# A change to a kernel

A Trainium2 kernel in raw Bass. Each change is traced through the code before it is run; then its result is given, and at the end why.

## The inputs

From the reference program:

~~~python
D_MODEL = 1024
BATCH = 1
SEQ = 512
DEPTH = 2
MIX_WIDTH = D_MODEL
PLE_DIM = 256
QBLOCK = 128
EPS = 1e-6
W_A = MIX_WIDTH // 4
POOL_WINDOWS = (2, 4, 8, 16)
N_POOL_GROUPS = 4
POOL_GC = W_A // N_POOL_GROUPS
W_B = MIX_WIDTH - W_A
DV_B = 128
H_B = W_B // DV_B
DK_B = DV_B // 2
B_ROT = DK_B // 4
ROPE_THETA = 500000.0
W_C = MIX_WIDTH // 2
DV_C = 128
H_C = W_C // DV_C
D_NOPE = 128
D_ROPE = 64
DQK_C = D_NOPE + D_ROPE
Q_LORA = 256
KV_LORA = 128
MLA_THETA = 10000.0
W_D = MIX_WIDTH - W_C
DK_D = 128
DV_D = 128
H_D = W_D // DV_D
CONV_K = 4
CHUNK = 64
CONV_CH = H_D * (2 * DK_D + DV_D)
EVEN_WIDTHS = (W_A, W_A, 2 * H_B * DK_B, 2 * H_B * DK_B, H_B * DV_B, W_B)
ODD_WIDTHS = (Q_LORA, KV_LORA, D_ROPE, W_C, CONV_CH, H_D, H_D, W_D)
N_MIXERS = 2
N_META = 16
BLOCK = 128
NEG_INF = -1e30
FOX_HEADS = 16
FOX_HEAD_DIM = D_MODEL // FOX_HEADS
FOX_IN = 3 * D_MODEL + FOX_HEADS
FOX_FORGET_BIAS = 2.0
HG_HEADS = 8
HG_KEY_DIM = 128
HG_VAL_DIM = D_MODEL // HG_HEADS
TOP_K = 2
def setup_inputs(seed=0):
    out = dict(first_inputs(seed))
    for name, value in second_inputs(seed + 1).items():
        if name != "x":
            out[name + "_2"] = value
    return out
def setup_inputs(seed=0):
    import zlib
    import numpy as np
    out = dict(_drawn_inputs(seed))
    spreads = {}
    factors = {'ev_pool_scale': 7.374,
     'ev_q_norm': 5.483,
     'ev_k_norm': 5.06,
     'ev_subln': 4.211,
     'od_q_a_norm': 8.0,
     'od_kv_a_norm': 8.0,
     'od_q_norm': 8.0,
     'od_k_norm': 8.0,
     'od_a_log': 2.766,
     'od_o_norm': 7.001,
     'meta_tokens_2': 3.446,
     'fox_norm_2': 6.846,
     'fox_b_f_2': 4.09,
     'fox_q_norm_2': 6.543,
     'fox_k_norm_2': 8.0,
     'hg_norm_2': 5.93,
     'hg_b_f_2': 29.049,
     'hg_lb_logits_2': 4.099,
     'hg_o_norm_2': 8.0,
     'moe_norm_2': 3.715,
     'moe_b_grp_2': 8.0,
     'moe_b_rt_2': 5.928}
    for name, (base, spread) in spreads.items():
        noise = np.random.default_rng([zlib.crc32(name.encode()), seed]).standard_normal(out[name].shape)
        drawn = base * np.exp(spread * noise) if base else spread * noise
        out[name] = jnp.asarray(drawn.astype(out[name].dtype))
    for name, factor in factors.items():
        out[name] = (out[name] * factor).astype(out[name].dtype)
    return out
~~~

## The kernel

This version passes the check below. Parts that the changes do not touch are left out, as marked.

~~~python
import math
import concourse.bass as bass
import numpy as np
from concourse import mybir
from contextlib import ExitStack
F32 = mybir.dt.float32
I32 = mybir.dt.int32
ALU = mybir.AluOpType
ACT = mybir.ActivationFunctionType
AX = mybir.AxisListType
P = 128
D = 1024
KD = D // P
SEQ, META = 512, 16
TOKENS = SEQ + META
EPS = 1e-6
TILES = [(0, META)] + [(META + P * i, P) for i in range(SEQ // P)]
NT = [(P * i, P) for i in range(4)] + [(SEQ, TOKENS - SEQ)]
XT = [1, 2, 3, 4]
ALLT = [0, 1, 2, 3, 4]
# ... lines 21 to 24 left out
DQK = DNOPE + DROPE
HD = 4
FH, FD = 16, 64
HG = 8
NEXP, GROUPS, EPG, DFF = 32, 4, 8, 512
ROWS = 64
OVER = 16
SLOTS = (NEXP + OVER) * ROWS
def host_constants():
# ... lines 34 to 38 left out
    c["future"] = np.where(i[None, :] <= i[:, None], 0.0, -NEG)
    c["tail_future"] = np.where((i[:, None] % 32 < 16) & (i[None, 0:16] > i[:, None] % 32), -NEG, 0.0)
    c["upto"] = (i[:, None] <= i[None, :])
    c["before"] = (i[:, None] < i[None, :])
    j = np.arange(32)
    pairs = lambda b: (j[:, None] // (2 * b) == j[None, :] // (2 * b)) & (j[:, None] // b % 2 == 0) & (j[None, :] // b % 2 == 1)
    c["masks"] = np.tile(np.concatenate([pairs(1 << n) for n in range(5)] + [np.eye(32)], 1), (4, 1))
    c["later"] = np.where(i[None, :] >= i[:, None], 0.0, NEG)
# ... lines 47 to 52 stand in the diff
    start = np.ones(TOKENS); start[[a for a, _ in TILES]] = 0
    c["carry"] = np.tile(start, (P, 1))
    t = np.arange(SEQ)
    c["pool"] = np.concatenate([np.repeat((1.0 / np.minimum(t + 1, w))[None], 64, 0) for w in (2, 4)] + [np.repeat((1.0 / np.minimum(t + 1, w))[None], 64, 0) for w in (8, 16)], 0).reshape(2, P, SEQ).transpose(1, 0, 2).reshape(P, 2 * SEQ)
    at, out = {}, []
    n = 0
    for k, v in c.items():
        at[k] = (n, v.shape[1])
# ... lines 61 to 63 left out
class Signal:
    def __init__(self, sem):
        self.sem, self.base, self.count = sem, 0, 0
    def up(self, step=1):
        self.count += step
        return self.sem, step
    def at(self, n):
        return self.sem, self.base + n
    def last(self):
        return self.at(self.count)
class Program:
    def __init__(self, nc, ctx, a, const_at):
        self.nc, self.ctx, self.a, self.const_at = nc, ctx, a, const_at
        self.signals = {}
        sb = lambda name, shape, dt=F32: ctx.enter_context(nc.sbuf_tensor(name, shape, dt))
        self.ring = sb("weight_ring", [P, 4, 4096])
        self.hT = sb("hidden_T", [P, KD, TOKENS])
        self.h = sb("hidden", [P, 5, D])
# ... lines 82 to 88 stand in the diff
        self.stop = 0
        self.chunks, self.slots, self.turns, self.earlier = [], [], [], []
        self.fed = 0
# ... lines 92 to 97 left out
    def sig(self, *names):
        out = []
        for n in names:
            if n not in self.signals:
                self.signals[n] = Signal(self.sem(n))
            s = self.signals[n]
            s.base += s.count
            s.count = 0
            out.append(s)
        return out if len(out) > 1 else out[0]
    def c(self, name):
        a, w = self.const_at[name]
        return self.const[:, a:a + w]
    def gain(self, n):
        return self.gains[:, n * KD:(n + 1) * KD]
    def take(self, *shape):
        n = int(np.prod(shape))
        ap = self.arena[:, self.top:self.top + n]
        self.top += n
        assert self.top <= self.arena_cols, (self.top, self.arena_cols)
        if len(shape) == 2:
            ap = ap.rearrange("p (a b) -> p a b", a=shape[0])
        if len(shape) == 3:
            ap = ap.rearrange("p (a b c) -> p a b c", a=shape[0], b=shape[1])
        return ap
    def plan(self, src, kchunks, width, slot=None):
        n = len(self.chunks)
        slot = n % 4 if slot is None else slot
        earlier = [i for i in range(n) if self.slots[i] == slot]
# ... lines 127 to 131 left out
    def weights(self, n):
# ... lines 133 to 138 left out
    def feed(self, sp, upto):
        upto = min(upto, len(self.chunks))
        while self.fed < upto:
            n = self.fed
            src, k, w = self.chunks[n]
# ... lines 144 to 151 left out
    loaded, angled, sined, chain, zeroed = g.sig("inputs_loaded", "angles_ready", "sines_ready", "vector_step", "padding_zeroed")
# ... lines 153 to 213 left out
def inverse_root(g, pool, out, sums, scale, chain, done, times=None):
# ... lines 215 to 223 left out
def stage_norm(g, tiles, gain, ring_upto, keep=None, ahead=None):
# ... lines 225 to 227 left out
    squared, rooted, scaled, transposed, moved, chain = g.sig("rows_squared", "norm_ready", "rows_scaled", "rows_transposed", "transposed_moved", "gpsimd_step")
    sq = g.take(2, D)
    rows = keep if keep is not None else g.take(2, D)
    nrows = 5 if keep is not None else 2
    ss, rs = g.take(5), g.take(5)
    normed = gain is not None
    with nc.Block() as block:
# ... lines 235 to 259 left out
        def _(dve):
# ... lines 261 to 267 left out
            for i, t in enumerate(tiles):
                a, n = TILES[t]
                for half in range(2):
                    dve.wait_ge(*transposed.at(i + 1))
                    src = g.psum[:, 2 * (i % 2) + half, :].rearrange("p (c n) -> p c n", c=4)[:, :, 0:n]
# ... lines 273 to 285 left out
        def _(pe):
            for i, t in enumerate(tiles):
# ... lines 288 to 292 left out
                for c in range(KD):
                    src = rows[0:n, i % nrows, c * P:(c + 1) * P] if normed else g.h[0:n, t, c * P:(c + 1) * P]
                    last = nc.tensor.transpose(g.psum[:, 2 * (i % 2) + c // 4, (c % 4) * P:(c % 4) * P + n], src, g.c("identity")[0:n, 0:n])
                last.then_inc(*transposed.up())
    g.top = mark
def products(nc, out, left, right):
    for i, (l, r) in enumerate(zip(left, right)):
        last = nc.tensor.matmul(out, l, r, start=i == 0, stop=i == len(left) - 1)
    return last
def rows_by_weights(g, pe, out, t, chunk, kchunks=KD, src=None):
    a, n = TILES[t]
    src = g.hT if src is None else src
# ... lines 305 to 311 left out
def stage_out(g, tiles, chunks, ring_upto, src=None):
    nc = g.nc
    mark = g.top
    ready, added, padded, parted, gathered = g.sig("product_ready", "residual_added", "padding_zeroed", "parts_placed", "parts_ready")
    if 0 in tiles:
        few, part = g.take(KD, 32), g.take(2, P)
    whole = [t for t in tiles if t]
    units = []
    for half in range(2):
# ... lines 321 to 342 left out
                        last = nc.tensor.matmul(g.psum[0:META, u % 4, j * P:(j + 1) * P], g.c("identity")[:, 32 * j:32 * j + META], part[:, half, :], start=True, stop=True)
# ... lines 344 to 373 left out
def stage_ple(g, layer, chunks, proj_chunk, ring_upto):
    nc = g.nc
    mark = g.top
    p_in, ready, gated, multiplied, added, proj_ready = g.sig("ple_input_loaded", "product_ready", "gate_ready", "gate_applied", "residual_added", "ple_product_ready")
# ... lines 378 to 427 left out
def stage_even_in(g, chunks, ring_upto):
    nc = g.nc
    ready, freed_a, freed_v, squared, summed, normed, rotated, transposed, placed, chain, gchain, gains_in, rooted = g.sig(
# ... lines 431 to 441 left out
    lv, pair = g.take(4, 64), g.take(2, 64)
    gain = g.take(2, 64)
    sq, qn = g.take(2, 384), g.take(2, 384)
    ss = g.take(2, 6)
# ... lines 446 to 468 left out
                    last = nc.tensor.transpose(g.psum[:, 6 + i % 2, j * P:(j + 1) * P], qn[:, i % 2, j * P:(j + 1) * P], g.c("identity"))
# ... lines 470 to 602 left out
        self.loaded, self.zeroed, self.pooled, self.mixed, self.chain, self.done = g.sig(
            "pool_weights_loaded", "padding_zeroed", "pooled", "pool_product_ready", "gpsimd_step", "pool_gated")
        self.wp = g.take(2, P)
        self.scale = g.take(2)
# ... lines 607 to 620 left out
        g, nc, s, chain, pooled = self.g, self.g.nc, self.s, self.chain, self.pooled
# ... lines 622 to 644 left out
    def products(self, pe):
        pe.wait_ge(*self.loaded.at(96))
        for n in range(2):
            pe.wait_ge(*self.pooled.at(n + 1))
            products(self.g.nc, self.g.psum[:, 5 + 2 * n, :], [self.wp[:, n, :]], [self.s[:, n, 0, 16:]]).then_inc(*self.mixed.up())
# ... lines 650 to 658 left out
    scored, peaked, expd, inverted, combined, turned, placed, mixed, taken, squared, rooted, rows_ready, rows_turned, rows_placed, chain, gchain, gated = g.sig(
        "scores_ready", "row_peaks", "exponentials", "totals_inverted", "maps_combined", "heads_transposed", "heads_placed", "mixed_ready", "mixed_taken",
        "heads_squared", "norm_ready", "rows_scaled", "rows_transposed", "rows_placed", "vector_step", "gpsimd_step", "gates_scaled")
    strip = g.small[:, 512:1024]
    peak, total, inv, coef = g.take(3, 2), g.take(3, 2), g.take(6, 2), g.take(3)
    sc, aT = g.take(3, 2, SEQ), g.take(2, SEQ)
# ... lines 665 to 687 left out
                    last = nc.tensor.transpose(g.psum[:, 4, k * P:(k + 1) * P], sc[:, j % 3, 0, k * P:(k + 1) * P], g.c("identity"))
# ... lines 689 to 700 left out
                    last = nc.tensor.transpose(g.psum[:, 7, c * P:(c + 1) * P], o[:, t % 2, (3 * half + c) * P:(3 * half + c + 1) * P], g.c("identity"))
# ... lines 702 to 775 left out
            def take(j):
                t, h = jobs[j]
                dve.wait_ge(*mixed.at(j + 1))
                if h == 0 and t >= 2:
                    dve.wait_ge(*rows_turned.at(2 * (t - 1)))
                v.tensor_scalar(o[:, t % 2, h * DVB:(h + 1) * DVB], mix_slot(j), inv[:, j % 6, 0:1], None, ALU.mult).then_inc(*taken.up())
# ... lines 782 to 809 left out
    up = [g.plan(g.a["od_w_uq"][0], 2, HC * DQK), g.plan(g.a["od_w_ukv"][0], 1, 1024)]
# ... lines 811 to 813 left out
    chunks, up, out = plans
# ... lines 815 to 821 left out
    keep = g.top
# ... lines 823 to 836 left out
    ready, freed_a, freed_v, zeroed, taps_in, convd, silud, chain = g.sig(
        "product_ready", "bank_read_by_scalar", "bank_read_by_vector", "padding_zeroed", "layer_vectors_loaded", "channels_convolved", "channels_activated", "vector_step")
    gates_in, exp_in, exps, logs, betas, gated, cumd, cum_read, decayed, squared, summed, rooted, gchain = g.sig(
        "gains_loaded", "exp_inputs", "gate_exps", "log_gates", "betas_ready", "decays_ready", "gates_cumulated", "exponents_ready",
        "decays_exped", "heads_squared", "heads_summed", "norm_ready", "gpsimd_step")
    taps = g.take(12, 4)
    acc = g.take(2, SEQ)
    sq = g.take(2, SEQ)
# ... lines 845 to 864 left out
    ones = g.c("upto")[:, P - 1:P]
# ... lines 866 to 1016 left out
    loaded, squared, rooted, scaled, transposed, moved, gchain = g.sig("gains_loaded", "rows_squared", "norm_ready", "rows_scaled", "rows_transposed", "transposed_moved", "gpsimd_step")
    gain = g.take(3)
    junk, rows = g.take(4, 384), g.take(4, 384)
    ss = g.take(8)
# ... lines 1021 to 1028 left out
                    last = nc.tensor.transpose(g.psum[:, t % 2, c * P:(c + 1) * P], rows[:, t, c * P:(c + 1) * P], g.c("identity"))
# ... lines 1030 to 1062 left out
    ready, copied, values_out, squared, summed, rooted, normed, rotated, transposed, placed, chain, gchain, gains_in = g.sig(
        "product_ready", "heads_copied", "values_copied", "heads_squared", "heads_summed", "norm_ready", "heads_normed",
        "heads_rotated", "heads_transposed", "heads_placed", "vector_step", "gpsimd_step", "gains_loaded")
    gain = [g.small[:, 320:512], g.take(DQK)]
    b = g.hT[:, 0:4, 0:2 * DQK].rearrange("p a (h d) -> p a h d", h=2)
    sq = g.take(2, 2, DQK)
    ss = g.take(4, 2)
# ... lines 1070 to 1079 left out
                    nc.tensor.transpose(g.psum[:, 4 + i % 2, j * P:(j + 1) * P], b[:, i % 4, j, 0:128], g.c("identity"))
                    last = nc.tensor.transpose(g.psum[0:64, 4 + i % 2, 256 + j * P:256 + (j + 1) * P], b[:, i % 4, j, 128:DQK], g.c("identity"))
# ... lines 1082 to 1170 left out
    scored, peaked, expd, turned, placed, mixed, rows_turned, rows_placed, chain, taken = g.sig(
        "scores_ready", "row_peaks", "probabilities", "heads_transposed", "heads_placed",
        "mixed_ready", "rows_transposed", "rows_placed", "vector_step", "mixed_taken")
# ... lines 1174 to 1191 left out
                nc.tensor.matmul(bank[:, t * P:cw(t)], g.c("identity"), g.c("causal"), start=False, stop=True).then_inc(*scored.up())
# ... lines 1193 to 1198 left out
                    last = nc.tensor.transpose(g.psum[:, 2 + j % 2, k * P:(k + 1) * P], pr[:, j % 2, k * P:(k + 1) * P], g.c("identity"))
# ... lines 1200 to 1211 left out
                    last = nc.tensor.transpose(g.psum[:, 6 + t % 2, c * P:(c + 1) * P], o[:, t % 2, c * P:(c + 1) * P], g.c("identity"))
# ... lines 1213 to 1257 left out
            def take(j):
                t, h = jobs[j]
                dve.wait_ge(*mixed.at(j + 1))
                if h == 0 and t >= 2:
                    if t - 1 > 0:
                        dve.wait_ge(*rows_turned.at(t - 1))
                s = total[:, j % 2:j % 2 + 1]
                v.reciprocal(s, s).then_inc(*chain.up())
                dve.wait_ge(*chain.last())
                v.scalar_tensor_tensor(o[:, t % 2, h * P:(h + 1) * P], g.psum[:, 4 + j % 2, 0:P], s, g.o_cgate[:, t, h * P:(h + 1) * P], ALU.mult, ALU.mult).then_inc(*taken.up())
# ... lines 1268 to 1286 left out
    level_prod, t_prod, u_prod, xs, ts, us, lows, placed, zeroed, chain, gchain = g.sig(
        "level_product", "inverse_product", "inverse_T_product", "reduced", "inverse", "inverse_T", "scan_product", "diagonals_placed",
        "padding_zeroed", "vector_step", "gpsimd_step")
    gains_in, gated, keys_by_state, queries_by_state, rests, solved, news, upds, state = g.sig(
        "gains_loaded", "gate_applied", "scores_ready", "product_ready", "scan_step", "mixed_ready", "mixed_taken", "updates_ready", "state_ready")
    mixed, started, outs, squared, rooted, normed, rows_turned, rows_placed = g.sig(
        "outputs_ready", "outputs_placed", "output_rows_ready", "heads_squared", "norm_ready", "heads_normed", "rows_transposed", "rows_placed")
# ... lines 1294 to 1707 left out
def stage_fox_in(g, forget, chunks, ring_upto):
    nc = g.nc
    ready, freed_a, freed_v, squared, summed, rooted, normed, transposed, placed, chain, gchain, gains_in = g.sig(
        "product_ready", "bank_read_by_scalar", "bank_read_by_vector", "heads_squared", "heads_summed", "norm_ready", "heads_normed",
        "heads_transposed", "heads_placed", "vector_step", "gpsimd_step", "gains_loaded")
    logits, gate, achain, cum_ready, cum_stored, padded, scaled_gain = g.sig(
# ... lines 1714 to 1720 left out
    sq, qn = g.take(2, 512), g.take(2, 512)
    ss = g.take(2, 8)
# ... lines 1723 to 1725 left out
    x, y, ones = (g.take(TOKENS)[0:FH, :] for _ in range(3))
# ... lines 1727 to 1740 left out
    with nc.Block() as block:
        @block.tensor
        def _(pe):
            def turn(i):
# ... lines 1745 to 1796 left out
        def _(act):
            def place(i):
# ... lines 1799 to 1802 left out
                if t == 4:
                    n = dst.shape[2] - SEQ
                    src = g.psum[:, 6 + i % 2, 0:P].rearrange("p (h n) -> p h n", h=4)[:, :, 0:n]
                else:
                    src = g.psum[:, 6 + i % 2, :].rearrange("p (h n) -> p h n", h=4)
# ... lines 1808 to 1871 left out
def stage_fox_attention(g):
# ... lines 1873 to 1888 left out
    with nc.Block() as block:
        @block.tensor
        def _(pe):
# ... lines 1892 to 1913 left out
            def turn(j):
# ... lines 1915 to 1998 left out
        def _(dve):
# ... lines 2000 to 2031 left out
            def evict(j):
                kind, p, t = jobs[j]
                if kind == "tail" and p == TAILS - 1:
                    dve.wait_ge(*mixed.at(j + 1))
                    v.tensor_copy(g.hT[:, :, SEQ:], g.psum[:, 6, 0:P].rearrange("p (c n) -> p c n", c=KD)).then_inc(*evicted.up())
                if kind == "pair" and t == 3:
                    dve.wait_ge(*mixed.at(j + 1))
                    v.tensor_copy(g.hT[:, p, 0:SEQ], g.psum[:, 6 + p % 2, :]).then_inc(*evicted.up())
# ... lines 2040 to 2044 left out
                if 1 <= j < N + 1:
                    invert(j - 1)
                if j >= 5:
                    evict(j - 5)
# ... lines 2049 to 2068 stand in the diff
        self.w = g.take(KD, GROUPS + NEXP)
        self.bias = g.take(GROUPS + NEXP)
        self.loaded = g.sig("router_loaded")
    def load(self, sp):
        w, bias, a, n = self.w, self.bias, self.a, self.layer
        sp.dma_start(w[:, :, 0:GROUPS], a["moe_w_grp_2"][n].rearrange("(k p) n -> p k n", p=P), allow_slow_non_contiguous=True).then_inc(*self.loaded.up(16))
        sp.dma_start(w[:, :, GROUPS:], a["moe_w_rt_2"][n].rearrange("(k p) n -> p k n", p=P)).then_inc(*self.loaded.up(16))
        sp.dma_start(bias[:, 0:GROUPS], a["moe_b_grp_2"][n:n + 1].to_broadcast([P, GROUPS])).then_inc(*self.loaded.up(16))
        sp.dma_start(bias[:, GROUPS:], a["moe_b_rt_2"][n:n + 1].to_broadcast([P, NEXP])).then_inc(*self.loaded.up(16))
def moe_layer(g, layer, ring_upto):
    g.top = 0
    keep = g.take(5, D)
# ... lines 2081 to 2084 left out
    weights = ExpertWeights(g, layer)
    router = Router(g, layer)
    tiles = XT if layer else ALLT
    stage_route(g, tiles, g.gain(4 + layer), keep, router, weights, gw, dest, over)
    stage_experts(g, layer, over, weights)
    g.top = 5 * D + 64
    stage_combine(g, tiles, gw, dest, ring_upto)
    g.top = 0
def stage_route(g, tiles, gain, keep, router, weights, gw, dest, over):
    nc = g.nc
    mark = g.top
# ... lines 2096 to 2109 stand in the diff
    pick = g.take(T, NEXP)
    el, e2 = g.take(T, EPG), g.take(T, EPG)
# ... lines 2112 to 2120 stand in the diff
    bc = lambda ap, n: ap.unsqueeze(2).to_broadcast([P, T, n])
    row = lambda ap, n: ap.unsqueeze(1).to_broadcast([P, T, n])
# ... lines 2123 to 2136 stand in the diff
                n = TILES[tiles[i]][1]
                pe.wait_ge(*scaled.at(i + 1))
                if i >= 2:
                    pe.wait_ge(*moved.at(2 * (i - 1)))
                for c in range(KD):
                    last = nc.tensor.transpose(g.psum[:, 2 * (i % 2) + c // 4, (c % 4) * P:(c % 4) * P + n], keep[0:n, i, c * P:(c + 1) * P], g.c("identity")[0:n, 0:n])
                last.then_inc(*transposed.up())
# ... lines 2144 to 2150 stand in the diff
            if lo_t == 0:
                turn(2)
                route(1)
                turn(3)
                route(0)
                route(2)
                turn(4)
            else:
                route(0)
                turn(2)
                route(1)
# ... lines 2162 to 2180 stand in the diff
                    square(i + 2)
# ... lines 2182 to 2187 stand in the diff
            nc.scalar.activation(ex, ex, ACT.Exp).then_inc(*gate_exp.up())
        @block.gpsimd
        def _(pool):
            for i, t in enumerate(tiles):
                n = TILES[t][1]
                pool.wait_ge(*(squared_v if i % 2 else squared).at(i // 2 + 1))
                inverse_root(g, pool, rs[0:n, i:i + 1], ss[0:n, i:i + 1], 1.0 / D, pchain, rooted)
            pool.wait_ge(*g.x_rows_zeroed.at(32))
            pool.wait_ge(*placed.at(1))
            for k in range(2):
                for i, t in enumerate(tiles):
                    n = TILES[t][1]
                    nc.gpsimd.indirect_dma_start(out=g.a["x_rows"], out_offset=bass.IndirectOffsetOnAxis(ap=dest[0:n, k, t:t + 1], axis=0),
                                                 in_=keep[0:n, i, :], in_offset=None).then_inc(*sent.up(16))
            pool.wait_ge(*sent.last())
        @block.vector
        def _(dve):
            v = nc.vector
            TT, TS, STT = v.tensor_tensor, v.tensor_scalar, v.scalar_tensor_tensor
            def step():
                dve.wait_ge(*chain.last())
            def first(onehot, values, peak, n):
                TT(onehot, values, bc(peak, n), ALU.is_equal).then_inc(*chain.up())
# ... lines 2211 to 2215 left out
                TT(onehot, row(g.c("iota")[:, 0:n], n), bc(idx, n), ALU.is_equal).then_inc(*chain.up())
                step()
            def move(i):
                a, n = TILES[tiles[i]]
                for half in range(2):
                    dve.wait_ge(*transposed.at(i + 1))
                    src = g.psum[:, 2 * (i % 2) + half, :].rearrange("p (c n) -> p c n", c=4)[:, :, 0:n]
                    TT(g.hT[:, 4 * half:4 * half + 4, a:a + n], src, gain[:, 4 * half:4 * half + 4].unsqueeze(2).to_broadcast([P, 4, n]), ALU.mult).then_inc(*moved.up())
            for i in range(1, T, 2):
# ... lines 2225 to 2237 stand in the diff
            v.tensor_reduce(gm, G, AX.X, ALU.max).then_inc(*chain.up())
            step()
            TT(gs, G, bc(gm, GROUPS), ALU.subtract).then_inc(*gated.up())
            first(goh, G, gm, GROUPS)
# ... lines 2242 to 2247 left out
            TT(grid(pick), grid(L[:, :, GROUPS:]), groups, ALU.mult).then_inc(*chain.up())
            step()
            v.tensor_reduce(el, pick.rearrange("p t (g e) -> p t e g", g=GROUPS), AX.X, ALU.add).then_inc(*chain.up())
# ... lines 2251 to 2257 left out
            step()
            first(o2, e2, m2, EPG)
            TT(ex, m2, m1, ALU.subtract).then_inc(*gated.up())
# ... lines 2261 to 2272 stand in the diff
            step()
            v.tensor_reduce(ovb, bg, AX.X, ALU.add).then_inc(*chain.up())
            v.tensor_reduce(rank, t1, AX.X, ALU.add).then_inc(*chain.up())
# ... lines 2276 to 2278 left out
            TT(obase, inc, ovb, ALU.subtract).then_inc(*chain.up())
            step()
            TS(obase, obase, float(ROWS), float(NEXP * ROWS - ROWS), ALU.mult, ALU.add).then_inc(*chain.up())
            step()
            TT(t1, OH, experts(obase), ALU.mult).then_inc(*chain.up())
# ... lines 2284 to 2286 left out
            TT(hi, hi, lo, ALU.subtract).then_inc(*chain.up())
            step()
            STT(hi, rank, float(ROWS), hi, ALU.is_ge, ALU.mult).then_inc(*chain.up())
            TT(lo, lo, rank, ALU.add).then_inc(*chain.up())
            step()
            TT(lo, lo, hi, ALU.add).then_inc(*chain.up())
# ... lines 2293 to 2313 left out
def stage_experts(g, layer, over, weights):
# ... lines 2315 to 2318 left out
    x_in, x_turned, x_placed, up_ready, hid, silu, h_turned, h_placed, dn_ready, y_placed, y_free0, y_free1 = g.sig(*names)
    up_in, dn_in, y_free = weights.up_in, weights.down_in, (y_free0, y_free1)
    gain = g.gain(4 + layer)
    up, down = weights.up, weights.down
# ... lines 2323 to 2326 left out
    aT = g.hT[:, 7, 0:256].rearrange("p (j r) -> p j r", j=2)
    y = [g.take(512), g.take(512)]
    xr, yr = g.a["x_rows"], g.a["y_rows"]
    PAIRS = NEXP // 2
    def load_rows(sp, blk, rows):
        return sp.dma_start(x[0:rows, :, :], xr[bass.ds(blk * ROWS, rows)].rearrange("r (a c) -> r a c", a=2))
    def tensor_rows():
        for c in range(KD):
            last = nc.tensor.transpose(g.psum[:, c // 4, (c % 4) * P:(c % 4 + 1) * P], x[:, c // 4, (c % 4) * P:(c % 4 + 1) * P], g.c("identity"))
        return last
    def place_rows():
# ... lines 2338 to 2345 stand in the diff
        return last
    def tensor_hidden():
# ... lines 2348 to 2357 stand in the diff
        a = eng.dma_start(rows[:, 0:512], y[n][0:64, :])
        b = eng.dma_start(rows[:, 512:], y[n][64:128, :])
        return a, b
    with nc.Block() as block:
# ... lines 2362 to 2392 stand in the diff
                for n in range(2):
                    act.wait_ge(up_ready.sem, 2 * i + (up_ready.base + n + 1))
                    nc.scalar.activation(s, g.psum[:, 2 + n, 0:256], ACT.Silu).then_inc(silu.sem, 1)
                    act.wait_ge(h_turned.sem, 2 * i + (h_turned.base + n + 1))
                    nc.scalar.activation(aT.rearrange("p j r -> p (j r)"), g.psum[:, 4, 0:256], ACT.Copy).then_inc(h_placed.sem, 1)
                    act.wait_ge(y_placed.sem, 2 * i + (y_placed.base + n + 1))
                    for ins in store(act, 2 * i + n, n):
                        ins.then_inc(y_free[n].sem, 16)
            for n in range(2):
                act.wait_ge(y_free[n].sem, y_free[n].base + 1 + 32 * PAIRS)
        @block.vector
        def _(dve):
            for n in range(2):
                nc.vector.memset(y[n], 0.0).then_inc(y_free[n].sem, 1)
            with dve.Fori(0, PAIRS) as i:
                dve.wait_ge(x_turned.sem, i + (x_turned.base + 1))
                place_rows().then_inc(x_placed.sem, 1)
                for n in range(2):
                    dve.wait_ge(silu.sem, 2 * i + (silu.base + n + 1))
                    nc.vector.tensor_tensor(act_, s, g.psum[:, 2 + n, 256:512], ALU.mult).then_inc(hid.sem, 1)
# ... lines 2413 to 2420 stand in the diff
    for sig in y_free:
        sig.count = 1 + 32 * PAIRS
    if not g.over_sems:
        g.over_sems = [g.sem("over_" + n) for n in ("done", "rows", "up", "down", "rows_T", "rows_placed", "up_ready", "silu", "gated", "hidden_T", "hidden_placed", "down_ready", "placed", "stored")]
    done, rows_l, up_l, down_l, rT, rp, ur, si, ga, hT_, hp, dr, pl, st = g.over_sems
    with nc.Block() as block:
        def each(eng, body):
            count = eng.value_load(over[0:1, OVER:OVER + 1], min_val=0, max_val=OVER)
# ... lines 2429 to 2433 left out
        def _(sp):
            def body(j):
                e = sp.value_load(over[0:1, bass.ds(j, 1)], min_val=0, max_val=NEXP - 1)
                sp.wait_ge(done, j + 1)
                load_rows(sp, j + NEXP, ROWS).then_inc(rows_l, 16)
                for half in range(2):
                    weights.load_up(sp, e, 0, half).then_inc(up_l, 16)
                weights.load_down(sp, e, 0).then_inc(down_l, 16)
            each(sp, body)
        @block.tensor
        def _(pe):
            def body(j):
                pe.wait_ge(rows_l, 16 * j + 16)
# ... lines 2447 to 2459 stand in the diff
            def body(j):
                act.wait_ge(ur, j + 1)
                nc.scalar.activation(s, g.psum[:, 2, 0:256], ACT.Silu).then_inc(si, 1)
                act.wait_ge(hT_, j + 1)
                nc.scalar.activation(aT.rearrange("p j r -> p (j r)"), g.psum[:, 4, 0:256], ACT.Copy).then_inc(hp, 1)
                act.wait_ge(pl, j + 1)
                for ins in store(act, j + NEXP, 0):
# ... lines 2467 to 2471 left out
        def _(dve):
            nc.vector.memset(y[0], 0.0).then_inc(done, 1)
            def body(j):
# ... lines 2475 to 2478 left out
                dve.wait_ge(dr, j + 1)
# ... lines 2480 to 2533 left out
def stage_hg(g, chunks, out):
    nc = g.nc
    ready, freed, vfreed, loaded, bound, exps, sig, kept, logs, chain, cumd = g.sig(
# ... lines 2537 to 2541 left out
    kturned, kplaced, upds, state, outs, squared, rooted, gchain, normed, gated, fin, moved, activated = g.sig(
# ... lines 2543 to 2563 left out
    halves = lambda ap, n: ap.rearrange("p (g two b) -> p g two b", two=2, b=1 << n)
# ... lines 2565 to 2594 left out
    with nc.Block() as block:
        @block.tensor
        def _(pe):
# ... lines 2598 to 2661 left out
            def scan(h, c):
                cols = slice(h * P, (h + 1) * P)
# ... lines 2664 to 2756 left out
        def _(act):
            def evict(u):
# ... lines 2759 to 2770 left out
                else:
                    nc.scalar.activation(g_g[:, x - 1, 512 * c:512 * c + 512], bank(u % 2), ACT.Copy).then_inc(*freed.up())
                    if x == 4:
                        act.wait_ge(*freed.last())
                        part = g_g[:, :, 512 * c:512 * c + 512]
# ... lines 2776 to 3035 left out
~~~

## The check

Each version is built for the chip and then run in the instruction-level simulator with its race detector on. The run must end, and the outputs must be finite and agree with the reference within bounds. A version can fail by a data race, a semaphore race, a deadlock, NaN or inf, wrong values, a read of memory that it has not written, or a refusal by the build. The simulator fills memory that was never written with NaN and refuses most reads of bytes that still belong to an earlier tile.

## Change 1, to the kernel above

~~~diff
--- before.py
+++ after.py
@@ -47,6 +47,7 @@
     c["freq"] = np.tile(np.concatenate([500000.0 ** (-np.arange(8) * 2.0 / 16), 10000.0 ** (-np.arange(32) * 2.0 / 64)]), (P, 1))
     c["iota"] = np.tile(np.arange(NEXP, dtype=np.float64), (P, 1))
     c["iota_far"] = c["iota"] + 1000.0
+    c["fresh"] = np.tile(np.arange(NEXP * len(TILES)) % len(TILES) > 0, (P, 1))
     c["leading"] = (i[:, None] < META)
     c["steps"] = np.tile(ROWS * np.arange(1, 9, dtype=np.float64), (P, 1))
     c["overs"] = np.tile(np.arange(OVER, dtype=np.float64), (P, 1))
@@ -82,7 +83,7 @@
         self.const = sb("constants", [P, const_at["pool"][0]])
         self.small = sb("small", [P, 1024])
         self.gains = sb("norm_gains", [P, 6 * KD])
-        self.arena_cols = 24760
+        self.arena_cols = 24600
         self.arena = sb("arena", [P, self.arena_cols])
         self.psum = ctx.enter_context(nc.psum_tensor("psum", [P, 8, 512], F32))
         self.top = 0
@@ -2049,20 +2050,21 @@
     g.top = mark
 class ExpertWeights:
     def __init__(self, g, layer):
-        self.up = [g.ring[:, 0:2, :].rearrange("p a (k n) -> p (a k) n", k=4), g.take(KD, D)]
-        self.down = [g.ring[:, 2 + n, :].rearrange("p (k n) -> p k n", k=4) for n in range(2)]
-        self.up_in = (g.sig("up_loaded_0", "up_second_loaded_0"), g.sig("up_loaded_1", "up_second_loaded_1"))
-        self.down_in = g.sig("down_loaded_0", "down_loaded_1")
+        self.up = [g.ring[:, 0:2, :].rearrange("p a (k n) -> p (a k) n", k=4), g.take(KD, D), g.take(KD, D)]
+        self.down = [ap.rearrange("p (k n) -> p k n", k=4) for ap in (g.ring[:, 2, :], g.ring[:, 3, :], g.arena[:, 0:4 * D])]
+        self.up_in = [g.sig(f"up_loaded_{n}", f"up_second_loaded_{n}") for n in range(3)]
+        self.down_in = g.sig("down_loaded_0", "down_loaded_1", "down_loaded_2")
         self.wu, self.wd = g.a["moe_w_up_2"][layer], g.a["moe_w_down_2"][layer]
     def load_up(self, sp, e, n, half):
         return sp.dma_start(self.up[n][:, 4 * half:4 * half + 4, :], self.wu[bass.ds(e, 1)].rearrange("a (two k p) f -> two p (a k) f", two=2, p=P)[half])
     def load_down(self, sp, e, n):
         return sp.dma_start(self.down[n], self.wd[bass.ds(e, 1)].rearrange("a (k p) f -> p (a k) f", p=P))
-    def first_pair(self, sp):
-        for n in range(2):
+    def first_three(self, sp):
+        for n in range(3):
             for half in range(2):
                 self.load_up(sp, n, n, half).then_inc(self.up_in[n][half].sem, 16)
-            self.load_down(sp, n, n).then_inc(self.down_in[n].sem, 16)
+            if n < 2:
+                self.load_down(sp, n, n).then_inc(self.down_in[n].sem, 16)
 class Router:
     def __init__(self, g, layer):
         self.layer, self.a = layer, g.a
@@ -2096,14 +2098,16 @@
     squared_v = g.sig("rows_squared_by_vector")
     squared, rooted, scaled, transposed, moved, pchain = g.sig("rows_squared", "norm_ready", "rows_scaled", "rows_transposed", "transposed_moved", "gpsimd_step")
     loaded = router.loaded
+    taken_v, taken_a, back = g.sig("bank_read_by_vector", "bank_read_by_scalar", "heads_transposed")
     ready, chain, gated, gate_exp, counted, counts_ready, placed, sent = g.sig(
         "product_ready", "vector_step", "exp_inputs", "gate_exps", "assignments_ready", "counts_ready", "logits_placed", "rows_sent")
     NL = GROUPS + NEXP
     lo_t, T = tiles[0], len(tiles)
     w, bias = router.w, router.bias
-    sq = g.take(2, D)
     ss, rs = g.take(5), g.take(5)
     L = g.take(T, NL)
+    turned_logits = g.take(T, P)
+    runs = g.take(NEXP, len(TILES))
     one = g.take(NEXP)
     gs, ge, goh = g.take(T, GROUPS), g.take(T, GROUPS), g.take(T, GROUPS)
     gm, gsum = g.take(T), g.take(T)
@@ -2112,9 +2116,9 @@
     o1, o2 = g.take(T, EPG), g.take(T, EPG)
     m1, m2, ex, den, idx = (g.take(T) for _ in range(5))
     OH = g.take(2, T, NEXP)
-    both = g.take(T, NEXP)
+    by_expert = g.take(NEXP, len(TILES))
     ovb, inc, base, obase = (g.take(NEXP) for _ in range(4))
-    big = g.take(OVER * NEXP)
+    big = turned_logits.rearrange("p t n -> p (t n)")[:, 0:OVER * NEXP]
     t1 = g.take(2, T, NEXP)
     rank, lo, hi = (g.take(2, T) for _ in range(3))
     ovf = g.take(OVER + 1)
@@ -2123,14 +2127,18 @@
     twice = lambda ap: ap.unsqueeze(1).to_broadcast([P, 2, T, NEXP])
     experts = lambda ap: ap.unsqueeze(1).unsqueeze(1).to_broadcast([P, 2, T, NEXP])
     ones = g.c("upto")[:, P - 1:P].to_broadcast([P, P])
-    logits = g.psum[:, 4, 0:T * NL].rearrange("p (t n) -> p t n", t=T)
-    C = g.psum[:, 5, 0:T * NEXP].rearrange("p (t e) -> p t e", t=T)
-    cnt = g.psum[:, 6, 0:NEXP]
+    part = [slice(0, NL), slice(64, 64 + NL)]
+    logits = g.psum[:, 6, 0:T * NL].rearrange("p (t n) -> p t n", t=T)
+    C_by_expert = g.psum[:, 7, 0:len(TILES) * NEXP].rearrange("p (e t) -> p e t", e=NEXP)
+    C = C_by_expert[:, :, 0:T].rearrange("p e t -> p t e")
+    cnt = g.psum[:, 5, 0:NEXP]
+    sides = [(slice(0, T - 1), g.psum[:, 4, 0:(T - 1) * P].rearrange("p (t n) -> p t n", n=P)),
+             (slice(T - 1, T), g.psum[:, 5, 0:P].rearrange("p (t n) -> p t n", n=P))]
     with nc.Block() as block:
         @block.sync
         def _(sp):
             router.load(sp)
-            weights.first_pair(sp)
+            weights.first_three(sp)
         @block.tensor
         def _(pe):
             def turn(i):
@@ -2144,7 +2152,17 @@
             def route(i):
                 a, n = TILES[tiles[i]]
                 pe.wait_ge(*moved.at(2 * (i + 2 if n < P else i + 1)))
-                products(nc, logits[:, i, :], [g.hT[:, k, a:a + P] for k in range(KD)], [w[:, k, :] for k in range(KD)]).then_inc(*ready.up())
+                out = sides[1][1][:, 0, :] if i == T - 1 else sides[0][1][:, i, :]
+                for k in range(KD):
+                    last = nc.tensor.matmul(out[part[k % 2], :], w[:, k, :], g.hT[:, k, a:a + P], start=k < 2, stop=k >= KD - 2)
+                last.then_inc(*ready.up())
+            def turn_back(side):
+                pe.wait_ge(*taken_v.at(side + 1))
+                pe.wait_ge(*taken_a.at(side + 1))
+                for i in range(T)[sides[side][0]]:
+                    for m in range(2):
+                        last = nc.tensor.matmul(logits[:, i, :], turned_logits[part[m], i, :], g.c("identity")[part[m], part[m]], start=m == 0, stop=m == 1)
+                last.then_inc(*back.up())
             turn(0)
             turn(1)
             pe.wait_ge(*loaded.at(64))
@@ -2162,19 +2180,24 @@
                 turn(3)
             route(T - 2)
             route(T - 1)
+            turn_back(0)
+            turn_back(1)
             pe.wait_ge(*counted.at(1))
-            nc.tensor.matmul(C, g.c("before"), both, start=True, stop=False)
-            for i in range(T - 1):
-                later = T - 1 - i
-                nc.tensor.matmul(C[:, i + 1:, :], ones, both[:, i:i + 1, :].to_broadcast([P, later, NEXP]), start=False, stop=i == T - 2)
-            products(nc, cnt, [ones] * T, [both[:, i, :] for i in range(T)]).then_inc(*counts_ready.up())
+            nc.tensor.matmul(C_by_expert, g.c("before"), by_expert, start=True, stop=False)
+            pe.wait_ge(*counted.at(2))
+            nc.tensor.matmul(cnt, ones, runs[:, :, len(TILES) - 1], start=True, stop=True).then_inc(*counts_ready.up())
+            nc.tensor.matmul(C_by_expert[:, :, 1:], ones, runs[:, :, 0:len(TILES) - 1], start=False, stop=True).then_inc(*counts_ready.up())
         @block.scalar
         def _(act):
             def square(i):
                 n = TILES[tiles[i]][1]
                 if i >= 2:
                     act.wait_ge(*squared.last())
-                nc.scalar.activation(sq[0:n, 0, :], g.h[0:n, tiles[i], :], ACT.Square, accum_out=ss[0:n, i:i + 1]).then_inc(*squared.up())
+                nc.scalar.activation(keep[0:n, i, :], g.h[0:n, tiles[i], :], ACT.Square, accum_out=ss[0:n, i:i + 1]).then_inc(*squared.up())
+            def take(side):
+                act.wait_ge(*ready.at(T - 1 + side))
+                cols, src = sides[side]
+                nc.scalar.activation(turned_logits[part[1], cols, :], src[part[1], :, :], ACT.Copy).then_inc(*taken_a.up())
             square(0)
             for i, t in enumerate(tiles):
                 if i % 2 == 0 and i + 2 < T:
@@ -2182,6 +2205,8 @@
                 n = TILES[t][1]
                 act.wait_ge(*rooted.at(i + 1))
                 nc.scalar.activation(keep[0:n, i, :], g.h[0:n, t, :], ACT.Copy, scale=rs[0:n, i:i + 1]).then_inc(*scaled.up())
+            take(0)
+            take(1)
             act.wait_ge(*gated.at(1))
             nc.scalar.activation(ge, gs, ACT.Exp).then_inc(*gate_exp.up())
             act.wait_ge(*gated.at(2))
@@ -2225,13 +2250,20 @@
                 r = slice(0, TILES[tiles[i]][1])
                 if i >= 3:
                     dve.wait_ge(*squared_v.last())
-                v.tensor_tensor_reduce(out=sq[r, 1, :], in0=g.h[r, tiles[i], :], in1=g.h[r, tiles[i], :], scale=1.0, scalar=0.0,
+                v.tensor_tensor_reduce(out=keep[r, i, :], in0=g.h[r, tiles[i], :], in1=g.h[r, tiles[i], :], scale=1.0, scalar=0.0,
                                        op0=ALU.mult, op1=ALU.add, accum_out=ss[r, i:i + 1]).then_inc(*squared_v.up())
             v.memset(one, 1.0).then_inc(*chain.up())
+            v.memset(by_expert, 0.0).then_inc(*chain.up())
             TS(base, g.c("iota"), float(ROWS), None, ALU.mult).then_inc(*chain.up())
+            def take(side):
+                dve.wait_ge(*ready.at(T - 1 + side))
+                cols, src = sides[side]
+                v.tensor_copy(turned_logits[part[0], cols, :], src[part[0], :, :]).then_inc(*taken_v.up())
             for i in range(T):
                 move(i)
-            dve.wait_ge(*ready.at(T))
+            take(0)
+            take(1)
+            dve.wait_ge(*back.at(2))
             TT(L, logits, row(bias, NL), ALU.add).then_inc(*chain.up())
             step()
             G = L[:, :, 0:GROUPS]
@@ -2261,12 +2293,14 @@
             for k, o in enumerate((o1, o2)):
                 TT(grid(OH[:, k, :, :]), groups, within(o), ALU.mult).then_inc(*chain.up())
             step()
-            TT(both, OH[:, 0, :, :], OH[:, 1, :, :], ALU.add).then_inc(*counted.up())
+            TT(by_expert[:, :, 0:T].rearrange("p e t -> p t e"), OH[:, 0, :, :], OH[:, 1, :, :], ALU.add).then_inc(*counted.up())
+            dve.wait_ge(*counted.at(1))
+            v.tensor_tensor_scan(runs.rearrange("p e t -> p (e t)"), g.c("fresh"), by_expert.rearrange("p e t -> p (e t)"), 0.0, ALU.mult, ALU.add).then_inc(*counted.up())
             TT(t1, OH, experts(base), ALU.mult).then_inc(*chain.up())
             step()
             v.tensor_reduce(lo, t1, AX.X, ALU.add).then_inc(*chain.up())
             step()
-            dve.wait_ge(*counts_ready.at(1))
+            dve.wait_ge(*counts_ready.at(2))
             bg = big[:, 0:NEXP * 8].rearrange("p (e j) -> p e j", e=NEXP)
             TT(bg, cnt.unsqueeze(2).to_broadcast([P, NEXP, 8]), g.c("steps").unsqueeze(1).to_broadcast([P, NEXP, 8]), ALU.is_gt).then_inc(*chain.up())
             TT(t1, OH, twice(C), ALU.mult).then_inc(*chain.up())
@@ -2338,8 +2372,8 @@
         for a in range(2):
             last = nc.vector.tensor_tensor(xT[:, a, :, :], g.psum[:, a, :].rearrange("p (k r) -> p k r", k=4), gain[:, 4 * a:4 * a + 4].unsqueeze(2).to_broadcast([P, 4, P]), ALU.mult)
         return last
-    def tensor_up(n, half):
-        wv = up[n].rearrange("p k (s q c) -> p k q s c", s=2, q=2)
+    def tensor_up(n, b, half):
+        wv = up[b].rearrange("p k (s q c) -> p k q s c", s=2, q=2)
         for k in range(4 * half, 4 * half + 4):
             for q in range(2):
                 last = nc.tensor.matmul(g.psum[64 * q:64 * q + 64, 2 + n, :].rearrange("p (s c) -> p s c", s=2), xT[:, k // 4, k % 4, ROWS * n:ROWS * n + ROWS], wv[:, k, q, :, :], start=k == 0, stop=k == KD - 1)
@@ -2348,10 +2382,10 @@
         for j in range(2):
             last = nc.tensor.transpose(g.psum[:, 4, j * P:(j + 1) * P], act_[:, j * P:(j + 1) * P], g.c("identity"))
         return last
-    def tensor_down(n):
+    def tensor_down(n, b):
         for k in range(4):
             for q in range(2):
-                last = nc.tensor.matmul(g.psum[64 * q:64 * q + 64, 6 + n, :], aT[:, k % 2, 64 * (k // 2):64 * (k // 2) + 64], down[n][:, k, 512 * q:512 * q + 512], start=k == 0, stop=k == 3)
+                last = nc.tensor.matmul(g.psum[64 * q:64 * q + 64, 6 + n, :], aT[:, k % 2, 64 * (k // 2):64 * (k // 2) + 64], down[b][:, k, 512 * q:512 * q + 512], start=k == 0, stop=k == 3)
         return last
     def store(eng, blk, n):
         rows = yr[bass.ds(blk * ROWS, ROWS)]
@@ -2362,31 +2396,51 @@
         @block.sync
         def _(sp):
             load_rows(sp, 0, P).then_inc(x_in.sem, 16)
-            with sp.Fori(1, PAIRS) as i:
-                sp.wait_ge(x_turned.sem, i + x_turned.base)
-                load_rows(sp, 2 * i, P).then_inc(x_in.sem, 16)
-                for n in range(2):
-                    sp.wait_ge(up_ready.sem, 2 * i + (up_ready.base + n - 1))
-                    for half in range(2):
-                        weights.load_up(sp, 2 * i + n, n, half).then_inc(up_in[n][half].sem, 16)
-                    sp.wait_ge(dn_ready.sem, 2 * i + (dn_ready.base + n - 1))
-                    weights.load_down(sp, 2 * i + n, n).then_inc(dn_in[n].sem, 16)
+            weights.load_down(sp, 2, 2).then_inc(dn_in[2].sem, 16)
+            def rows_of(p):
+                sp.wait_ge(x_turned.sem, p + x_turned.base)
+                load_rows(sp, 2 * p, P).then_inc(x_in.sem, 16)
+            def expert(e, b):
+                sp.wait_ge(up_ready.sem, e + (up_ready.base - 2))
+                for half in range(2):
+                    weights.load_up(sp, e, b, half).then_inc(up_in[b][half].sem, 16)
+                sp.wait_ge(dn_ready.sem, e + (dn_ready.base - 2))
+                weights.load_down(sp, e, b).then_inc(dn_in[b].sem, 16)
+            rows_of(1)
+            with sp.Fori(0, 4) as i:
+                for j in range(3):
+                    expert(6 * i + (3 + 2 * j), 2 * j % 3)
+                    rows_of(3 * i + (2 + j))
+                    expert(6 * i + (4 + 2 * j), (2 * j + 1) % 3)
+            for p in (14, 15):
+                expert(2 * p - 1, (2 * p - 1) % 3)
+                rows_of(p)
+                expert(2 * p, 2 * p % 3)
+            expert(31, 31 % 3)
         @block.tensor
         def _(pe):
-            with pe.Fori(0, PAIRS) as i:
-                pe.wait_ge(x_in.sem, 16 * i + (x_in.base + 16))
+            def expert(e, turn, n, b):
+                pe.wait_ge(up_in[b][0].sem, 16 * turn + (up_in[b][0].base + 16))
+                tensor_up(n, b, 0)
+                pe.wait_ge(up_in[b][1].sem, 16 * turn + (up_in[b][1].base + 16))
+                tensor_up(n, b, 1).then_inc(up_ready.sem, 1)
+                pe.wait_ge(hid.sem, e + (hid.base + 1))
+                tensor_hidden().then_inc(h_turned.sem, 1)
+                pe.wait_ge(h_placed.sem, e + (h_placed.base + 1))
+                pe.wait_ge(dn_in[b].sem, 16 * turn + (dn_in[b].base + 16))
+                tensor_down(n, b).then_inc(dn_ready.sem, 1)
+            def pair(p):
+                pe.wait_ge(x_in.sem, 16 * p + (x_in.base + 16))
                 tensor_rows().then_inc(x_turned.sem, 1)
-                pe.wait_ge(x_placed.sem, i + (x_placed.base + 1))
-                for n in range(2):
-                    pe.wait_ge(up_in[n][0].sem, 16 * i + (up_in[n][0].base + 16))
-                    tensor_up(n, 0)
-                    pe.wait_ge(up_in[n][1].sem, 16 * i + (up_in[n][1].base + 16))
-                    tensor_up(n, 1).then_inc(up_ready.sem, 1)
-                    pe.wait_ge(hid.sem, 2 * i + (hid.base + n + 1))
-                    tensor_hidden().then_inc(h_turned.sem, 1)
-                    pe.wait_ge(h_placed.sem, 2 * i + (h_placed.base + n + 1))
-                    pe.wait_ge(dn_in[n].sem, 16 * i + (dn_in[n].base + 16))
-                    tensor_down(n).then_inc(dn_ready.sem, 1)
+                pe.wait_ge(x_placed.sem, p + (x_placed.base + 1))
+            with pe.Fori(0, 5) as i:
+                for j in range(6):
+                    if j % 2 == 0:
+                        pair(3 * i + j // 2)
+                    expert(6 * i + j, 2 * i + j // 3, j % 2, j % 3)
+            pair(15)
+            for e in (30, 31):
+                expert(e, e // 3, e % 2, e % 3)
         @block.scalar
         def _(act):
             with act.Fori(0, PAIRS) as i:
@@ -2413,8 +2467,10 @@
                     dve.wait_ge(dn_ready.sem, 2 * i + (dn_ready.base + n + 1))
                     dve.wait_ge(y_free[n].sem, 32 * i + (y_free[n].base + 1))
                     nc.vector.tensor_copy(y[n], g.psum[:, 6 + n, :]).then_inc(y_placed.sem, 1)
-    for sig in (x_in, *up_in[0], *up_in[1], *dn_in):
-        sig.count = 16 * PAIRS
+    x_in.count = 16 * PAIRS
+    for b in range(3):
+        for sig in (*up_in[b], dn_in[b]):
+            sig.count = 16 * len(range(b, NEXP, 3))
     x_turned.count = x_placed.count = PAIRS
     for sig in (up_ready, hid, silu, h_turned, h_placed, dn_ready, y_placed):
         sig.count = NEXP
@@ -2447,13 +2503,13 @@
                 tensor_rows().then_inc(rT, 1)
                 pe.wait_ge(rp, j + 1)
                 pe.wait_ge(up_l, 32 * j + 32)
-                tensor_up(0, 0)
-                tensor_up(0, 1).then_inc(ur, 1)
+                tensor_up(0, 0, 0)
+                tensor_up(0, 0, 1).then_inc(ur, 1)
                 pe.wait_ge(ga, j + 1)
                 tensor_hidden().then_inc(hT_, 1)
                 pe.wait_ge(hp, j + 1)
                 pe.wait_ge(down_l, 16 * j + 16)
-                tensor_down(0).then_inc(dr, 1)
+                tensor_down(0, 0).then_inc(dr, 1)
             each(pe, body)
         @block.scalar
         def _(act):
~~~

### Trace

1. Hunks in order.
- Host constants: `fresh`, 160 columns, 0 where the index mod 5 is 0. The arena goes from 24760 to 24600 columns.
- `ExpertWeights`: three `up` buffers (ring 0:2 and two arena takes), three `down` buffers (ring 2, ring 3, arena 0:4096), and nine signals in place of six. `first_three` loads up 0..2 and down 0..1.
- `stage_route` takes: `sq`, `both` and a separate `big` go; `turned_logits`, `runs` and `by_expert` arrive. Logits move to bank 6, C to bank 7, cnt to bank 5, and transposed logits use banks 4 and 5.
- PE: `route` uses column halves; `turn_back` is added; counting uses `by_expert` and `runs`.
- ACT and DVE: squares write into `keep`; `take` copies are added; a memset and a scan are added.
- `stage_experts`: buffer index `b` is separated from bank index `n`; SP and PE loops are unrolled by six experts; final counts change; the overflow path passes `b=0`.

2. Constant and space. `const` grows by 160 columns and the arena shrinks by 160, so total SBUF is unchanged. Arena use in `moe_layer`: the reset `g.top = 5 * D + 64` suggests 5184 before the weights. Two takes of 8192 give 21568, and the router adds 288+36, giving 21892. Route at T=5 takes: ss/rs 10, L 180, turned 640, runs 160, one 32, gates 60, gm/gsum 10, pick 160, el/e2 40, o1/o2 40, five of T 25, OH 320, by_expert 160, four NEXP 128, t1 320, rank/lo/hi 30, ovf 17. That is 2332, so the top is 24224 columns, or 96896 bytes against 98400. Any takes in the short omitted runs have 376 columns of slack. `stage_experts` takes `y` 1024 for 22916; its omitted lines place `x`, `xT`, `s`, `act_`, while the visible `aT` lives in `g.hT[:, 7, ...]`. Whether another stage needed more than 24600 stands in omitted lines.

3. Does `down[2]` at arena 0:4096 damage `keep`? `keep` is the source of the row scatters. `first_three` skips down 2 (`if n < 2`), and Pool ends with `pool.wait_ge(*sent.last())`. The load of down 2 comes in the next block. The last read of `down[2]` is expert 29, before `stage_combine`. `gw` and `dest` start beyond 5120. Closed.

4. Squares into `keep`. ACT writes `keep[0:n, i, :]` for even i, DVE for odd i. The later Copy overwrites that row after `act.wait_ge(*rooted.at(i + 1))`. Pool produces that root only after waiting for `squared` or `squared_v` of the same tile, so both write pairs are ordered by semaphores.

5. `route`. w[:, k, :] is 128×36 stationary and hT is 128×128 moving, so the output is 36×128 at partitions 0..35 for even k and 64..99 for odd k. k=0 and k=1 each start. The Trainium skill (PSUM) clears bits per bank and written quadrant: quadrants 0-1 against 2-3, so neither start clears the other sum. Each tile's start in the same bank comes after the tile issued before it is complete. The increment sits on k=7; matmuls complete in program order by the TensorE page, so k=6 is covered. Tile 0 reads columns 0:128 and still waits for the next tile's move.

6. `take`. The first waits for ready T-1: 4 in layer 0, 3 in layer 1. `route(T-1)` is last in both orders, so bank 4 is finished while bank 5 may be written. DVE reads partitions 0..35 and ACT 64..99 of one bank: different quadrants, no collision. `turned_logits` rows 36..63 and 100..127 stay unwritten; are they read? `turn_back` slices `part[m]` only. Closed.

7. `turn_back`. lhsT is 36×128 and the identity block is 36×36 with equal start partitions 0 or 64, so bank 6 receives even sum plus odd sum. Start is on m=0 and the add on m=1. The two matmuls use row tiles 0 and 64 and write the same bank and quadrants back to back. The Trainium skill (PSUM) warns that different row tiles must not access one bank at once; on silicon this is a collision hazard with no wait between them. Would the check raise it? PE instructions share one ordered queue, and the page puts starts and completions in program order, but it does not say that this removes the overlap. This remains the chief open risk. In dataflow terms the sum is right.

8. Counting. The memset of `by_expert` increments chain, and the `step()` after L waits for it well before the TT. In layer 1 column t=4 stays zero. The scan waits for `counted.at(1)` and forms state = fresh*state + value, which resets at each expert's t=0: counts 2,1,0,3,1 give 2,3,3,6,7. `runs[:, :, 4]` is the total, for T=4 as well. C starts with `before @ by_expert` over 160 columns, then adds runs t=0..3 into t=1..4: exactly the earlier tiles' totals. PE waits for counted 1 and 2, DVE for counts_ready 2. Bank 5 was read by both takes before `turn_back(1)`, so the cnt write is ordered.

9. `big` aliases `turned_logits`: 512 of 640 (T=5) or 512 (T=4) columns. DVE writes it after back 2, so PE's reads and, through taken_a, ACT's write precede it. Closed.

10. SP expert loop. `expert(3, 0)` waits for up_ready 1 and dn_ready 1: expert 0 has left buffer 0. i=0 issues experts 3,5,7 on b=0,2,1 and 4,6,8 on b=1,0,2, all equal to e mod 3. Middle trip i=2 runs 15..20. i=3 ends at expert 26 and rows 13. The tail issues 27, rows 14, 28, 29, rows 15, 30, 31. No expert is missed.

11. PE. i=0 runs experts 0..5 with turns 0,0,0,1,1,1 and pairs 0,1,2; i=4 runs 24..29 with turns 8 and 9 and pairs 12..14; then pair 15 and 30, 31 with turn 10. Expert 31 waits for 16*10+16 = 176 on buffer 1, and experts 1,4,...,31 are 11 loads: 176. Final counts 11, 11, 10 match. Each buffer has one load in flight per semaphore, so no early crossing.

12. Cycle check. `rows_of(2)` waits for x_turned 2, reached after PE finishes expert 1 and transposes pair 1, whose rows SP issued before the loop. Expert 2 was preloaded; `expert(3)` needs only expert 0 finished. Expert 4 needs dn_ready 2, met before pair 1. SP's waits always name work whose inputs it issued earlier. At the tail expert 31 waits for dn_ready 29, with 29 and 30 loaded already. No cycle.

13. Banks 2+n, 4 and 6+n keep their old alternation by n = e mod 2. The overflow path uses up[0] and down[0] after the block. Its `load_up(sp, e, 0, half)` matches `tensor_up(0, 0, half)`.

14. Early loads into the larger arena range touch 5184..21568 while the `x_rows_zeroed` DMAs may still be outstanding; their source stands in omitted lines, so no finding rests on it.

15. Weighing. The counts, buffers and values close. The riskiest new access is the row-tile pair into bank 6 in `turn_back`, ordered only by PE program order; next comes arena space in unseen stages. The closing line for the reused up buffers is `sp.wait_ge(up_ready.sem, e + (up_ready.base - 2))`. The forecast is a pass, with the bank 6 pair as the main doubt.

Verdict before the run: it passes the check (chance of passing: 73 in 100).

### Result

The version failed with a data race.

~~~text
PsumBankConflict: PSUM bank conflict (core 0): PE WRITE(psum) and the earlier PE WRITE(psum) both use PSUM bank 6, partitions 0-31, and nothing orders them: the earlier instruction is PE instruction #3841 and engine PE is only synchronized with PE instructions through #3832. PSUM collision: two Tensor Engine matmuls from different row tiles (stationary operands at SBUF partitions 0 and 64, tiling mode 64x128) write the same PSUM bank quadrant (partitions 0-127 and 0-127) without ordering. The PE array runs different row tiles of one tiling mode concurrently; on trn2 this is NRT error 1004 (PSUM_COLLISION) at 4 or more fp32 columns per matmul and silently wrong sums at 1-2 columns.
Prior Instruction I-9621 :  PE Matmult wait:S[bank_read_by_scalar]>=43 out=[dt.float32@psum_set+3072:[[4096, 128], [1, 36]]] in=[dt.float32@constants_set:[[1794, 36], [1, 36]], dt.float32@arena_set+22058:[[24600, 36], [1, 128]]] start_tensor_calc=True stop_tensor_calc=False tile_size=(64, 128) tile_position=(0, 0) 
Current Instruction I-9622 :  PE Matmult out=[dt.float32@psum_set+3072:[[4096, 128], [1, 36]]] in=[dt.float32@constants_set+114880:[[1794, 36], [1, 36]], dt.float32@arena_set+1596458:[[24600, 36], [1, 128]]] start_tensor_calc=False stop_tensor_calc=True tile_size=(64, 128) tile_position=(64, 0) 
~~~

## Trying a fix

Step 7 found this fault: I-9621 and I-9622 are one `turn_back` pair, at tile positions (0, 0) and (64, 0), both writing bank 6 unordered. The repair must put both products on one row tile, with turned_logits rows 36..63 and 100..127 zeroed because the full-height read includes them.

~~~diff
--- before.py
+++ after.py
@@ -2162,5 +2162,5 @@
                 for i in range(T)[sides[side][0]]:
                     for m in range(2):
-                        last = nc.tensor.matmul(logits[:, i, :], turned_logits[part[m], i, :], g.c("identity")[part[m], part[m]], start=m == 0, stop=m == 1)
+                        last = nc.tensor.matmul(logits[:, i, :], turned_logits[:, i, :], g.c("identity")[:, part[m]], start=m == 0, stop=m == 1)
                 last.then_inc(*back.up())
             turn(0)
@@ -2255,5 +2255,7 @@
             v.memset(one, 1.0).then_inc(*chain.up())
             v.memset(by_expert, 0.0).then_inc(*chain.up())
+            v.memset(turned_logits, 0.0).then_inc(*chain.up())
             TS(base, g.c("iota"), float(ROWS), None, ALU.mult).then_inc(*chain.up())
+            step()
             def take(side):
                 dve.wait_ge(*ready.at(T - 1 + side))
~~~

Both matmuls now contract all 128 partitions from one row tile, so queue order suffices. `identity[:, part[m]]` picks 36 rows and multiplies the rest, finite after the memset, by zero. The added `step()` precedes every `move`; `moved` and then `ready` order the memset before ACT's copy. No space is added, and `chain` is read through `last()`. The expert loops have not yet been reached and remain the main doubt; a pass is expected. Chance of passing: 80 in 100.

The patched version passed the check.

The run confirms that the pair was the only fault the check found; the patched version was not run on a chip. The patch cures the fault: both products use one row tile. The word "must" in the try was too strong: a semaphore wait between the two writes, or a separate bank for each product, would also keep the row tiles apart. It gives up the narrow operands, since each matmul now reads 128 rows, and the added `step()` also waits for `one`, `by_expert` and `base`. The memset and `step()` were not tested alone. "`chain` is read through `last()`" rests partly on left-out lines.

## Why change 1 failed

The rule that decides the case is on the Trainium skill's PSUM page: different row tiles may not access one bank at the same time, and software must order them. Before the change, `products(nc, logits[:, i, :], ...)` used stationary operands of full height, so one row tile wrote the bank.

A chip would be harmed: the page measured error 1004 for such pairs at 4 or more columns, and this pair has 36.

The trace in hindsight. Step 7 found the pair and rightly kept it as the chief open risk. The false step is step 15, which still forecast a pass; that forecast needed ordered starts and completions to separate the writes. The TensorE page describes row tiles running concurrently, starting about 4 ns apart, while still completing in order. So completion order does not exclude an overlap. Printed `part = [slice(0, NL), slice(64, 64 + NL)]` with one `logits[:, i, :]` was enough.

Step 2's running sum also started 24 columns high. For T = 5 the message puts `turned_logits` at 22058, where the trace's sum gives 21892 + 190 = 22082. The sum took 5184 from `g.top = 5 * D + 64`; the true start is 5160, and step 14's range becomes 5160..21544. Step 2 also counted `el/e2` and `o1/o2` at 40 columns a pair, but each of the four is `g.take(T, EPG)`, 5 * 8 = 40 columns, so its 2332 should be 2412. The top is 21868 + 2412 = 24280, still within 24600, and the slack is 320 columns, not 376.

To carry over. When matmuls of one tiling mode have stationary operands on different row tiles, check that no two of them write the same PSUM bank and quadrant without a wait or an explicit drain between them, whether they accumulate in one group or write separate results. PE program order does not stop row tiles from overlapping.
